# A change to a kernel

A Trainium2 kernel in raw Bass. Each change is traced through the code before it is run; then its result is given, and at the end why.

## The inputs

From the reference program:

~~~python
D_MODEL = 1024
BATCH = 1
SEQ = 512
DEPTH = 1
EPS = 1e-6
D_MIX = D_MODEL
HG_HEADS = 4
HG_DK = 128
HG_DV = 128
HG_WIDTH = HG_HEADS * HG_DV
HG_CHUNK = 64
NSA_HEADS = 8
NSA_KV_GROUPS = 2
NSA_HD = 64
NSA_WIDTH = NSA_HEADS * NSA_HD
NSA_KV = NSA_KV_GROUPS * NSA_HD
CMP_BLOCK = 32
CMP_STRIDE = 16
CMP_HIDDEN = 256
SEL_BLOCK = 64
N_SEL = 16
WINDOW = 512
Q_BLOCK = 128
ROPE_THETA = 10000.0
N_EXPERTS = 64
TOP_K = 8
N_GROUPS = 8
TOPK_GROUPS = 4
EXPERT_HIDDEN = 256
SHARED_HIDDEN = 256
ROUTED_SCALE = 2.5
EXPERT_BLOCK = 128
IN_SPLITS = (HG_WIDTH,) * 4 + (NSA_WIDTH,) + (NSA_KV,) * 6 + (3 * NSA_HEADS,)
IN_COLS = 4 * HG_WIDTH + NSA_WIDTH + 6 * NSA_KV + 3 * NSA_HEADS
DEPTH_2 = 2
HEAD_DIM = 64
N_Q_HEADS = 8
N_KV_HEADS = 2
ATTN_WIDTH = N_Q_HEADS * HEAD_DIM
KV_WIDTH = N_KV_HEADS * HEAD_DIM
LRU_HEADS = 4
LRU_WIDTH = LRU_HEADS * HEAD_DIM
CONV_GROUPS = 4
CONV_WIDTH = CONV_GROUPS * HEAD_DIM
MIX_WIDTH = ATTN_WIDTH + LRU_WIDTH + CONV_WIDTH
WINDOW_2 = 128
def setup_inputs(seed=0):
    out = dict(first_inputs(seed))
    for name, value in second_inputs(seed + 1).items():
        if name != "x":
            out[name + "_2"] = value
    return out
def setup_inputs(seed=0):
    import zlib
    import numpy as np
    out = dict(_drawn_inputs(seed))
    spreads = {}
    factors = {'norm1_g': 2.745,
     'hg_norm_g': 5.719,
     'cmp_pos_k': 8.0,
     'cmp_b1_k': 44.363,
     'cmp_b1_v': 43.662,
     'attn_sinks_2': 3.595,
     'lru_gate_a_b_2': 25.472,
     'lru_gate_x_b_2': 8.0,
     'g_final_2': 8.108,
     'cmp_pos_v': 6.705,
     'norm2_g': 3.924}
    for name, (base, spread) in spreads.items():
        noise = np.random.default_rng([zlib.crc32(name.encode()), seed]).standard_normal(out[name].shape)
        drawn = base * np.exp(spread * noise) if base else spread * noise
        out[name] = __import__('jax').numpy.asarray(drawn.astype(out[name].dtype))
    for name, factor in factors.items():
        out[name] = (out[name] * factor).astype(out[name].dtype)
    return out
~~~

## The kernel

This version passes the check below. Parts that the changes do not touch are left out, as marked.

~~~python
from contextlib import ExitStack, contextmanager
import numpy as np
import concourse.bass as bass
from concourse import mybir
F32 = mybir.dt.float32
F32R = mybir.dt.float32r
I32 = mybir.dt.int32
U32 = mybir.dt.uint32
BF16 = mybir.dt.bfloat16
ACT = mybir.ActivationFunctionType
ALU = mybir.AluOpType
AX = mybir.AxisListType
P = 128
S = 512
D = 1024
# ... lines 16 to 20 left out
E, TOPK, GROUPS, TOPG = 64, 8, 8, 4
EH = 256
# ... lines 23 to 25 left out
AHEAD = 6
FT = 22
# ... lines 28 to 49 left out
class Chain:
    def __init__(self, eng, sem, base=0):
        self.eng, self.sem, self.base, self.n = eng, sem, base, 0
    def __call__(self, ins):
        self.n += 1
        ins.then_inc(self.sem, 1)
        self.eng.wait_ge(self.sem, self.base + self.n)
def in_pairs(eng, n, body, first=0):
# ... lines 58 to 63 left out
class Modulation:
    CHUNK = 1024
    def __init__(self, k, w, at, row, b, out, wk, slots=2, name=""):
# ... lines 67 to 69 left out
        self.loaded = [k.sem(f"mod{name}_loaded{s}") for s in range(slots)]
        self.summed, self.finished = k.sem(f"mod{name}_rows_summed"), k.sem(f"mod{name}_finished")
# ... lines 72 to 95 left out
class Weights:
    def __init__(self, k):
        self.k, self.nc = k, k.nc
        self.raw, self.high, self.low = (k.sb(n, [P, 2, 2 * D], dt) for n, dt in (("raw", F32), ("high", F32R), ("low", F32R)))
        self.loaded = [k.sem(f"loaded{s}") for s in range(2)]
        self.high_done, self.low_done, self.used = k.sems("high_done low_done used")
# ... lines 102 to 111 left out
    def split_high(self, act, r, s):
# ... lines 113 to 116 left out
        self.nc.scalar.activation(self.high[:, q], self.raw[:, q], ACT.Copy).then_inc(self.high_done, 1)
    def split_low(self, dve, r, s):
        q = self.slot(s)
        dve.wait_ge(self.high_done, 2 * r + (s + self.base + 1))
        self.nc.vector.tensor_tensor(self.low[:, q], self.raw[:, q], self.high[:, q].bitcast(F32), ALU.subtract)\
# ... lines 122 to 131 left out
class Root:
    def __init__(self, k, g, scale, sq, ps, made, name="root"):
        self.k, self.nc, self.g, self.scale, self.sq, self.ps, self.made = k, k.nc, g, scale, sq, ps, made
        self.squared, self.paired, self.summed, self.logged, self.rooted = (
            k.sem(f"{name}_{x}") for x in ("squared", "paired", "summed", "logged", "rooted"))
# ... lines 137 to 161 left out
    def root(self, act):
        act.wait_ge(self.summed, 5)
        self.nc.scalar.activation(self.k.rstd[:], self.ps, ACT.Ln, bias=self.k.eps[:, 0:1], scale=1.0 / D).then_inc(self.logged, 1)
# ... lines 165 to 168 left out
class Apply:
    def __init__(self, k, xn, parts, shift):
        self.k, self.nc, self.xn, self.parts, self.shift = k, k.nc, xn, parts, shift
        self.xn_ready, self.high_done, self.low_done = k.sems("xn_ready h_high h_low")
    def multiply_first(self, pe, banks, part, idle):
        idle_products(self.k, pe, idle)
        mm, (high, low) = self.nc.tensor.matmul, self.parts
# ... lines 176 to 192 left out
    def vector(self, dve):
# ... lines 194 to 196 left out
        for n in range(KD):
            dve.wait_ge(self.high_done, n + 1)
            self.nc.vector.scalar_tensor_tensor(out=self.parts[1][:, n, :], in0=self.xn[n], scalar=self.shift[:, n:n + 1],
                                                in1=self.parts[0][:, n, :].bitcast(F32), op0=ALU.add, op1=ALU.subtract)\
                .then_inc(self.low_done, 1)
class ExpertWeights:
# ... lines 203 to 209 stand in the diff
    def load_up_half(self, sp, s, e, j):
        sp.dma_start(self.raw[:, s, j].rearrange("p (k n) -> p k n", k=KD // 2),
                     self.t["exp_gu"][bass.ds(e, 1), :, j * KD // 2:(j + 1) * KD // 2, :].rearrange("a p k n -> (a p) k n"))\
            .then_inc(self.up_in[s][j], 16)
    def load_up(self, sp, s, e):
        for j in range(2):
            self.load_up_half(sp, s, e, j)
    def load_down(self, sp, s, e):
        sp.dma_start(self.raw[:, s, 2].rearrange("p (k n) -> p k n", k=2),
                     self.t["exp_dn"][bass.ds(e, 1)].rearrange("a p k n -> (a p) k n")).then_inc(self.down_in[s], 16)
    def split_high(self, nc, act, r, s, j):
        act.wait_ge(self.up_in[s][j], 16 * (r + 1))
        nc.scalar.activation(self.high[:, j].rearrange("p k n -> p (k n)"), self.raw[:, s, j], ACT.Copy).then_inc(self.w_high, 1)
    def split_low(self, nc, dve, r, s, j):
        dve.wait_ge(self.w_high, 4 * r + 2 * s + j + 1)
        nc.vector.tensor_tensor(self.low[:, j].rearrange("p k n -> p (k n)"), self.raw[:, s, j],
                                self.high[:, j].rearrange("p k n -> p (k n)").bitcast(F32), ALU.subtract).then_inc(self.w_low, 1)
    def down_piece(self, s, j):
        return self.raw[:, s, 2, j * D:(j + 1) * D]
# ... lines 229 to 246 stand in the diff
        self.vals, self.late = k.sb("vals", [P, TT, 11, E], BF16), k.sb("late", [P, 2, TT, 11], BF16)
        self.sum = k.sb("sum", [P, TT, 11])
        self.block, self.is_here, self.of_block = k.sb("block", [P, TT, E]), k.sb("is_here", [P, TT, E], BF16), k.sb("of_block", [P, TT, 11, E], BF16)
        self.matrix = k.sb("matrix", [P, 2, TT, BLK], BF16)
        self.table = k.sb("table", [P, NBLK + AHEAD, 3])
        self.all, self.ends = k.sb("all", [P, BLK], BF16), k.sb("ends", [P, 9], BF16)
        self.picked, self.at = k.sb("picked", [P, TT, E]), k.sb("at", [P, TT * E + E])
        self.ps = k.psum("table", 1)
        self.here, self.found, self.compared, self.done, self.ready = (
            k.sem(n) for n in ("here", "found", "compared", "table_done", "table_ready"))
# ... lines 257 to 269 left out
    def compare(self, dve, r, s, at):
# ... lines 271 to 295 left out
class Kernel:
    def __init__(self, nc, t):
        self.nc, self.t = nc, t
        sb = nc.alloc_sbuf_tensor
# ... lines 300 to 310 left out
        self.c_row = sb("c_row", [P, D], F32)
        self.stages = 0
        self.h_rows = nc.dram_tensor("h_rows", (S, D), F32).ap()
        self.y_rows = nc.dram_tensor("y_rows", (S * TOPK, D), F32).ap()
# ... lines 315 to 320 left out
    def sem(self, name):
        return self.nc.alloc_semaphore(self.tag + name)
    def sems(self, names):
        return [self.sem(n) for n in names.split()]
    def sb(self, name, shape, dt=F32):
        return self.nc.alloc_sbuf_tensor(self.tag + name, shape, dt)
# ... lines 327 to 334 left out
    def start(self, next_w, first_row, second_row, row_ready):
        nc, t, w = self.nc, self.t, self.weights
        SLOTS, CH = 4, Modulation.CHUNK
        with self.stage("start"):
# ... lines 339 to 341 left out
            loaded, halves = [self.sem(f"loaded{s}") for s in range(SLOTS)], [self.sem(f"half{n}") for n in range(2 * SLOTS)]
            (vec_loaded, row_loaded, x_loaded, ones_done, there, c_ready, abs_done, lb_sub, lb_done, chain_s, summed) = self.sems(
                "vec_loaded row_loaded x_loaded ones_done there c_ready abs_done lb_sub lb_done chain summed")
            root = Root(self, self.v("norm1_g"), self.mod[:, 8:16], [sq[:, n, :] for n in range(KD)], ps[:, 1, :], there)
            with nc.Block() as block:
# ... lines 347 to 385 left out
                def _(dve):
                    chain, v, poly = Chain(dve, chain_s), nc.vector, self.decay
                    dve.wait_ge(vec_loaded, 16)
                    v.tensor_tensor(self.lb[:], self.v("lb0"), self.v("lb1"), ALU.subtract).then_inc(lb_sub, 1)
# ... lines 390 to 431 left out
    def parts(self, name):
        with self.nc.sbuf_tensor(f"h_high_{name}", [P, KD, S], F32R) as high, \
                self.nc.sbuf_tensor(f"h_low_{name}", [P, KD, S], F32R) as low:
            yield high, low
    def mm3(self, out, w, x, start, stop):
        mm = self.nc.tensor.matmul
        mm(out, w[0], x[0], start=start, stop=False)
        mm(out, w[0], x[1], start=False, stop=False)
        return mm(out, w[1], x[0], start=False, stop=stop)
    def feed_forward(self, layer, sub, then, beside=None, late=False):
        nc, m = self.nc, 24 * sub
        w_gu, w_dn = (self.t[f"ffn{1 + sub // 2}_{x}"][layer] for x in ("gu", "dn"))
        with nc.sbuf_tensor(f"sq_f{layer}{sub}", [P, KD, S], F32) as sq:
# ... lines 445 to 449 left out
    def gated_layer(self, h, sq, shift, gate, w_gu, w_dn, then, beside=None, late=False):
# ... lines 451 to 454 left out
        with self.stage("ffn"):
            with nc.sbuf_tensor(self.tag + "scratch", [P, 2 * FT, S], F32) as scratch:
# ... lines 457 to 459 left out
            half = self.sb("half", [P, KD])
# ... lines 461 to 467 left out
            gate_ps, silu_done, hid_done, hid_seen, hid_high_done, hid_low_done, half_done, out_done, added = self.sems(
                "gate_products silu_done hidden_done hidden_seen hidden_high_done hidden_low_done half_done out_done added")
            root = Root(self, next_g, next_scale, [sq[:, n, :] for n in range(KD)], ps[:, 0, :], added)
            if late:
                late_sum, late_sq = scratch[:, FT - 1, :], (scratch[:, FT - 2, :], scratch[:, 2 * FT - 2, :])
                late_rstd = sq[:, 0, :]
                late_squared, late_added, late_summed, late_logged, late_rooted, late_normed = self.sems(
                    "late_squared late_added late_summed late_logged late_rooted late_normed")
            with nc.Block() as block:
# ... lines 477 to 499 left out
                def _(pe):
# ... lines 501 to 511 left out
                    def up(r, s):
                        w.ready(pe, r, s)
                        pe.wait_ge(hid_done, 2 * r + s + 1)
                        for bank, sem in ((0, gate_ps), (1, w.used)):
                            for k in range(KD):
                                mm = up_piece(s, bank, k)
                            mm.then_inc(sem, 1)
                    def down_piece(r, s, a, n, **flags):
                        x = [t_[:, bass.ds(4 * r + 2 * s + a, 1), :].rearrange("p a t -> p (a t)") for t_ in (hid_high, hid_low)]
                        return self.mm3(ps[:, n, :], w.part(s, slice(a * D + n * P, a * D + (n + 1) * P)), x, **flags)
# ... lines 522 to 582 left out
                def _(act):
                    act.sem_inc(hid_low_done, 2)
                    def split(r, s):
                        w.split_high(act, r, s)
# ... lines 587 to 597 left out
                    def late_root():
# ... lines 599 to 602 left out
                        nc.scalar.activation(r, ps[:, 6, :], ACT.Ln, bias=self.eps[:, 0:1], scale=1.0 / D).then_inc(late_logged, 1)
# ... lines 604 to 620 left out
                def _(dve):
                    dve.sem_inc(hid_done, 2)
                    def split(r, s):
                        w.split_low(dve, r, s)
# ... lines 625 to 664 left out
                    nc.vector.tensor_scalar(half[:], gate, 0.5, None, ALU.mult).then_inc(half_done, 1)
# ... lines 666 to 679 left out
    def first_mixer(self):
        nc, t, xT = self.nc, self.t, self.xT
        with ExitStack() as ctx:
# ... lines 683 to 685 left out
            second_row, row_ready = self.sems("second_row row_ready")
            self.start([t["w_in"][n].rearrange("p k n -> p (k n)") for n in range(2)], first_row, second_row, row_ready)
            tile = lambda name, shape, dt=F32: ctx.enter_context(nc.sbuf_tensor(name, shape, dt))
            with nc.sbuf_tensor("first_high", [P, KD, S], F32R) as hh, nc.sbuf_tensor("first_low", [P, KD, S], F32R) as hl:
# ... lines 690 to 745 left out
            (tile_done, evacuated, misc_done, misc_free, small_loaded, chain_s, x_loaded, pos_added, wg_high, wg_low, con_loaded) = self.sems(
                "tile_done evacuated misc_done misc_free small_loaded chain x_loaded pos_added wg_high wg_low con_loaded")
            (f_done, k_done, mm_done, grown, levels_out, roped, pc_zeroed, cmp_scored, cmp_masked, cmp_exp, cmp_scaled, cmp_turned,
             cmp_copied, hid_done) = self.sems(
                "f_done k_done mm_done grown levels_out roped pc_zeroed cmp_scored cmp_masked cmp_exp cmp_scaled cmp_turned cmp_copied "
                "hid_done")
            v_zeroed = self.sem("v_zeroed")
            (scores, masked, topped, expd, scaled, turned, copied, products, out_high, out_low, rooted, normed, hg_out, hg_high,
             hg_low, out_used, out_done, added) = self.sems(
# ... lines 755 to 764 left out
            with nc.Block() as block:
# ... lines 766 to 811 left out
                def _(pe):
# ... lines 813 to 868 left out
                    def hidden(n, name, pieces):
# ... lines 870 to 1091 left out
                def _(act):
                    a = nc.scalar.activation
                    def split(n, tiles=0, outs=0):
                        act.wait_ge(w.loaded[n % 2], 16 * (n // 2 + 1))
                        if tiles:
                            act.wait_ge(tile_done, tiles)
                        if outs:
                            act.wait_ge(out_used, outs)
                        a(w.high[:, n % 2], w.raw[:, n % 2], ACT.Copy).then_inc(w.high_done, 1)
# ... lines 1101 to 1104 left out
                    def turned_tile(tile, name):
                        act.wait_ge(misc_done, misc[name] + 1)
                        a(proj[:, tile, :], bank(MISC), ACT.Copy).then_inc(misc_free, 1)
# ... lines 1108 to 1122 left out
                    def copy_misc(out, name, cols):
                        act.wait_ge(misc_done, misc[name] + 1)
                        a(out, bank(MISC)[:, 0:cols], ACT.Copy).then_inc(misc_free, 1)
# ... lines 1126 to 1128 left out
                    a(wgh[:], wg[:], ACT.Copy).then_inc(wg_high, 1)
# ... lines 1130 to 1186 left out
                    a(ptc[:].rearrange("p g c t -> p g (c t)"), ps[:, 5:7, :], ACT.Copy).then_inc(cmp_copied, 1)
# ... lines 1188 to 1201 left out
                    def copy(i):
# ... lines 1203 to 1206 left out
                        a(pt[:, 0:n], flat(ps[:, 4:6, :])[:, 0:n], ACT.Copy).then_inc(copied, 1)
                    def out_to_high(qt):
                        act.wait_ge(products, last_of[qt] + 1)
                        a(hh[:, 4:8, qt * P:(qt + 1) * P], bank(6).rearrange("p (j t) -> p j t", j=4), ACT.Copy).then_inc(out_high, 1)
# ... lines 1211 to 1215 left out
                    for i in range(ITEMS + 2):
# ... lines 1217 to 1233 left out
                        if i - 1 in RECURRENT:
                            hd = RECURRENT.index(i - 1)
                            act.wait_ge(hg_out, hd + 1)
                            a(hh[:, hd, :], q[:, hd, :], ACT.Copy).then_inc(hg_high, 1)
# ... lines 1238 to 1248 left out
                def _(dve):
                    v = nc.vector
                    chain = Chain(dve, chain_s)
                    def split(n):
                        if n - 1 in RAW:
                            dve.wait_ge(w.low_done, n)
                        dve.wait_ge(w.high_done, splits.index(n) + 1)
                        v.tensor_tensor(w.low[:, n % 2], w.raw[:, n % 2], w.high[:, n % 2].bitcast(F32), ALU.subtract)\
                            .then_inc(w.low_done, 1)
# ... lines 1258 to 1289 left out
                    def compressed_top():
# ... lines 1291 to 1299 left out
                        v.tensor_tensor(seen, seen, wide(ctop[:]), ALU.subtract).then_inc(cmp_masked, 1)
# ... lines 1301 to 1312 left out
                    v.tensor_tensor(wgl[:], wg[:], wgh[:].bitcast(F32), ALU.subtract).then_inc(wg_low, 1)
# ... lines 1314 to 1431 left out
                    def recurrent_low(hd):
                        dve.wait_ge(hg_high, hd + 1)
                        v.tensor_tensor(hl[:, hd, :], q[:, hd, :], hh[:, hd, :].bitcast(F32), ALU.subtract).then_inc(hg_low, 1)
# ... lines 1435 to 1467 left out
    def second_mixer(self, layer, then):
# ... lines 1469 to 1474 left out
        with ExitStack() as ctx:
# ... lines 1476 to 1479 left out
            with nc.sbuf_tensor(f"sq_2{layer}", [P, KD, S], F32) as sq:
# ... lines 1481 to 1498 left out
            (tile_done, evacuated, small_loaded, chain_s, out_done, added) = self.sems(
                "tile_done evacuated small_loaded chain out_done added")
            (v_turned, v_copied, scores, masked, topped, expd, scaled, turned, copied, products, out_high, out_low) = self.sems(
                "v_turned v_copied scores masked topped expd scaled turned copied products out_high out_low")
            (conv_done, gate_ps, gated, loga, tanh_done, decay_done, mult_in, rooted, hidden, hid_high, hid_low) = self.sems(
# ... lines 1504 to 1511 left out
            with nc.Block() as block:
# ... lines 1513 to 1523 left out
                def _(pe):
# ... lines 1525 to 1573 left out
                    def multiply(i):
# ... lines 1575 to 1578 left out
                        half = i % 2
# ... lines 1580 to 1642 left out
                def _(act):
                    a = nc.scalar.activation
                    def split(n):
                        if 2 <= n < SLABS + 2:
                            act.wait_ge(tile_done, 2 * n - 2)
                            act.sem_inc(w.used, 1)
                        w.split_high(act, 0, n)
# ... lines 1650 to 1659 left out
                    def copy(i):
# ... lines 1661 to 1663 left out
                        a(pt[:, 0:blocks(i), :], psT[:, 0:blocks(i), :], ACT.Copy).then_inc(copied, 1)
                    def out_to_high(qt):
                        act.wait_ge(products, 2 * qt + 2)
                        a(hh[:, 0:4, qt * P:(qt + 1) * P], psO.rearrange("p (j t) -> p j t", j=4), ACT.Copy).then_inc(out_high, 1)
                    def hid_to_high(src, k):
                        a(hh[:, k, :], src, ACT.Copy).then_inc(hid_high, 1)
# ... lines 1670 to 1678 left out
                    a(proj[:, 3, :], psT[:, 0, :], ACT.Copy).then_inc(v_copied, 1)
# ... lines 1680 to 1691 left out
                    for i in range(STEPS):
# ... lines 1693 to 1711 left out
                        if i == 5:
                            act.wait_ge(hidden, 1)
# ... lines 1714 to 1718 left out
                    for n in range(2):
                        act.wait_ge(hidden, 2 + n)
# ... lines 1721 to 1729 left out
                def _(dve):
                    v = nc.vector
                    chain = Chain(dve, chain_s)
                    def split(n):
                        w.split_low(dve, 0, n)
                    def find_top(i):
# ... lines 1736 to 1740 left out
                        n, half = blocks(i), i % 2
                        raw = psS.rearrange("p b (a n) -> p (b a) n", a=2)[:, :, 0:n * P]
                        v.tensor_tensor(seen(i), raw, bias[:, 4 * half:4 * half + 4, (2 - n) * P:2 * P], ALU.add).then_inc(masked, 1)
                        dve.wait_ge(masked, i + 1)
                        chain(v.tensor_reduce(four(top, i), seen(i), AX.X, ALU.max, negate=True))
                        chain(v.tensor_tensor(four(top, i), four(top, i), anti[:, 4 * half:4 * half + 4], ALU.min))
                        v.tensor_tensor(four(sunk, i), sink[:, 4 * half:4 * half + 4], four(top, i), ALU.add).then_inc(topped, 1)
# ... lines 1748 to 1753 left out
                    def out_to_low(qt):
                        dve.wait_ge(out_high, qt + 1)
                        part = lambda x: x[:, 0:4, qt * P:(qt + 1) * P]
                        v.tensor_tensor(part(hl), psO.rearrange("p (j t) -> p j t", j=4), part(hh).bitcast(F32), ALU.subtract)\
                            .then_inc(out_low, 1)
                    def hid_to_low(src, k):
                        dve.wait_ge(hid_high, k - 3)
                        v.tensor_tensor(hl[:, k, :], src, hh[:, k, :].bitcast(F32), ALU.subtract).then_inc(hid_low, 1)
# ... lines 1762 to 1791 left out
                    for i in range(STEPS):
# ... lines 1793 to 1810 left out
                        if i == 4:
                            split(7)
                            dve.wait_ge(evacuated, 10)
                            v.tensor_tensor(flat(th), flat(xc), proj[:, 8:10, :].rearrange("p n t -> p (n t)"), ALU.mult).then_inc(hidden, 1)
# ... lines 1815 to 1826 left out
                    for n in range(2):
                        dve.wait_ge(evacuated, 15 + n)
                        v.tensor_tensor(proj[:, 14 + n, :], proj[:, 14 + n, :], proj[:, 12 + n, :], ALU.mult).then_inc(hidden, 1)
# ... lines 1830 to 1846 left out
    def store(self):
        nc, xT = self.nc, self.xT
        with self.stage("store"):
            out = self.sb("out", [P, KD, S])
            normed, stored = self.sems("normed stored")
# ... lines 1852 to 1860 left out
                        sp.wait_ge(normed, n + 1)
                        sp.dma_start(self.t["out"][n * P:(n + 1) * P, :], out[:, n, :]).then_inc(stored, 16)
                    sp.wait_ge(stored, 16 * KD)
    def moe(self, expert_tiles, then):
        nc = self.nc
        with ExitStack() as ctx:
# ... lines 1867 to 1873 stand in the diff
                weights, tables = ExpertWeights(self, expert_tiles), Tables(self)
                weights.dn_high = dn_high
                block_expert, used_pairs = self.sb("block_expert", [1, P], I32), self.sb("used_pairs", [1, 1], I32)
                late_expert = self.sb("late_expert", [P, 1])
                xg = self.sb("xg", [P, 2, D])
                gathered = [self.sem(f"gathered{s}") for s in range(2)]
                self.route(hid, hT, wg, xg, gathered, late_expert, used_pairs, weights, tables)
                self.experts(hid, hT, wg, even, then, xg, gathered, late_expert, block_expert, used_pairs, weights, tables)
    def route(self, hid, hT, wg, xg, gathered, late_expert, used_pairs, weights, tables):
# ... lines 1883 to 1885 left out
        with self.stage("route"):
            xn = self.sb("xn", [P, 4, S])
            rows = weights.raw[:, 1, 0:2].rearrange("p j n -> p (j n)").rearrange("p (c n) -> p c n", c=TT)
# ... lines 1889 to 1899 left out
            (wr_loaded, shared_loaded, xn_ready, h_done, expert_logits, logits_out, token_logits, scored, chain_s, rows_turned, rows_copied,
             rows_stored, picked_s, places, constants, vals_done, up, silu_done, hidden, idx_ready, cleared, kept) = self.sems(
                "wr_loaded shared_loaded xn_ready h_done expert_logits logits_out token_logits scored chain rows_turned rows_copied "
                "rows_stored picked places constants vals_done up silu_done hidden idx_ready cleared kept")
            cut = lambda x: x[:].rearrange("p c e -> p (c e)")
            with nc.Block() as block:
                @block.sync
                def _(sp):
                    sp.dma_start(wr[:], t["router_w"]).then_inc(wr_loaded, 16)
                    sp.dma_start(wg[:], t["sh_gu"]).then_inc(shared_loaded, 16)
                    for j in range(2):
                        weights.load_up_half(sp, 0, 0, j)
# ... lines 1912 to 1914 left out
                    weights.load_down(sp, 0, 0)
                    weights.load_down(sp, 1, 1)
                    sp.wait_ge(rows_stored, 16 * TT)
                    weights.load_up(sp, 1, 1)
# ... lines 1919 to 1969 left out
                def _(act):
# ... lines 1971 to 1976 left out
                    a(logits[:], ps[:, LOGITS, :], ACT.Copy).then_inc(logits_out, 1)
                    act.wait_ge(token_logits, 1)
                    a(cut(score), ps[:, SCORES, 0:M], ACT.Sigmoid).then_inc(scored, 1)
                    for c in range(TT):
                        b = FOUR + 2 * (c % 2)
                        act.wait_ge(rows_turned, c + 1)
                        a(rows[:, c, :].rearrange("p (b n) -> p b n", b=2), ps[:, b:b + 2, :], ACT.Copy).then_inc(rows_copied, 1)
                    for j in range(2):
                        weights.split_high(nc, act, 0, 0, j)
# ... lines 1986 to 1988 left out
                    a(tables.at[:], ps[:, PLACES, 0:M + E], ACT.Copy).then_inc(kept, 1)
# ... lines 1990 to 2012 left out
                def _(dve):
# ... lines 2014 to 2054 left out
                    chain(v.tensor_tensor(tables.vals[:, :, 6, :], rank_at[:], picked512[:], ALU.subtract))
# ... lines 2056 to 2060 left out
                    for i in (7, 8):
                        chain(v.tensor_copy(tables.vals[:, :, i, :], w[:]))
                        chain(v.tensor_tensor(w[:], w[:], tables.vals[:, :, i, :], ALU.subtract))
# ... lines 2064 to 2070 left out
                    for n in range(2):
                        tables.compare(dve, 0, n, tables.vals[:, :, 0, n])
                    for n in range(2):
                        tables.read(dve, 0, n)
                    weights.split_low(nc, dve, 0, 0, 0)
                    dve.wait_ge(up, 2)
                    dve.wait_ge(silu_done, 1)
                    v.tensor_tensor(hid[:, 0, :], sg[:], ps[:, FOUR + 2, :], ALU.mult).then_inc(hidden, 1)
# ... lines 2079 to 2082 left out
    def experts(self, hid, hT, wg, even, then, xg, gathered, late_expert, block_expert, used_pairs, weights, tables):
        nc, xT, t, w = self.nc, self.xT, self.t, self.weights
# ... lines 2085 to 2087 left out
        FIRST = R_ALWAYS - AHEAD // 2
        H = KD // 2
        with self.stage("experts"):
            raw = weights.raw
            high, low = weights.high, weights.low
            with nc.sbuf_tensor(self.tag + "acc", [P, TT, D], F32) as acc:
                pass
# ... lines 2095 to 2102 stand in the diff
            eb, half, spare = (y[:, 0, 5 * E + i:5 * E + i + 1] for i in range(3))
            place, cnt = tables.at[:, 0:TT * E].rearrange("p (c e) -> p c e", e=E), tables.at[:, TT * E:]
            psX, psG, psH, psY = self.psum("x", 2), self.psum("g", 2), self.psum("h", 1), self.psum("y", 2)
            stored = [self.sem(f"stored{s}") for s in range(2)]
            (idx_ready, out_idx_ready, x_turned, x_high, x_low, gu_done, silu_done, hid_done, h_turned, h_high, h_low,
             y_high, y_free, idx_seen, y_seen, experts_out, back, chain_s, late_found) = self.sems(
                "idx_ready out_idx_ready x_turned x_high x_low gu_done silu_done hid_done h_turned h_high h_low y_high y_free idx_seen y_seen experts_out back chain late_found")
            w_low, y_done = weights.w_low, weights.y_done
# ... lines 2111 to 2113 left out
            red = hsum[:].rearrange("p (c t) -> p c t", c=2)
# ... lines 2115 to 2126 left out
            out_banks = ((psX[:, 0, :], psX[:, 1, :]), (psG[:, 0, :], psG[:, 1, :]), (psH[:, 0, :], tables.ps[:, 0, :]),
                         (psY[:, 0, :], psY[:, 1, :]))
            out = lambda c, n: out_banks[c][n // 4][:, (n % 4) * P:(n % 4 + 1) * P]
            cols = lambda c: slice(c * P, (c + 1) * P)
            row_in = [[self.sem(f"row{j}_{c}") for c in range(TT)] for j in range(TOPK)]
            all_stored, wd_loaded, summed, turned, added, up_done, up_silu, hidden_done = self.sems(
                "all_stored wd_loaded summed turned added shared_up shared_silu shared_hidden")
            gain_s, gain_done, weighed, reduced, totals, logged, pre_s = self.sems("gain_s gain_done weighed reduced totals logged pre_s")
            def used(eng):
                eng.wait_ge(late_found, 1)
                return eng.value_load(used_pairs[0:1, 0:1], min_val=R_ALWAYS, max_val=R)
            def pipelined(eng, steps, late_steps=None, start=0, between=None, after=None):
                with eng.Fori(start, FIRST) as r:
# ... lines 2140 to 2142 left out
                pairs = used(eng)
                def late(r, between=None):
                    for s in range(2):
                        for ahead, step in late_steps or steps:
# ... lines 2147 to 2152 left out
                            else:
                                with eng.If(r + on < pairs):
                                    step(r + on, q)
                with eng.Fori(FIRST, R_ALWAYS - (1 if between else 0)) as r:
# ... lines 2157 to 2159 left out
                with eng.If(pairs > R_ALWAYS):
                    with eng.Fori(R_ALWAYS, R) as r:
                        with eng.If(r < pairs):
                            late(r)
            with nc.Block() as block:
                @block.sync
                def _(sp):
                    def up(r, s, e):
                        weights.wait_up(sp, r, s)
                        weights.load_up(sp, s, e)
                    def down(r, s, e):
                        weights.wait_down(sp, r, s)
                        weights.load_down(sp, s, e)
# ... lines 2173 to 2215 left out
                    for c in range(TT):
                        sp.wait_ge(y_done, E - 1 + c // 2)
# ... lines 2218 to 2231 left out
                def _(pool):
# ... lines 2233 to 2241 left out
                    def scatter(r, s):
# ... lines 2243 to 2248 left out
                        pool.wait_ge(y_high, n + 2)
# ... lines 2250 to 2281 left out
                def _(pe):
# ... lines 2283 to 2291 left out
                    def gate_up(r, s):
                        n = 2 * r + s
                        pe.wait_ge(x_low, n + 2)
                        for j in range(2):
                            pe.wait_ge(w_low, 2 * n + j + 1)
                            for k in range(H):
                                c = slice((H * j + k) * P, (H * j + k + 1) * P)
                                mm = self.mm3(psG[:, s, :], (xh[:, s, c], xl[:, s, c]), (high[:, j, k, :], low[:, j, k, :]),
                                              start=j == k == 0, stop=j == 1 and k == H - 1)
                            mm.then_inc(gu_done, 1)
                    def turn_h(r, s):
                        pe.wait_ge(hid_done, 2 * r + s + 1)
                        for k in range(2):
                            mm = nc.tensor.transpose(psH[:, 0, k * P:(k + 1) * P], sg[:, s, k * P:(k + 1) * P], ident)
# ... lines 2306 to 2320 stand in the diff
                    def late_table(r, s):
                        tables.multiply(pe, r, s, lambda c: tables.late[:, s, c, 1:10])
                    for n in range(2):
                        turn_x(0, n)
                    table(1, 0)
                    gate_up(0, 0)
                    table(1, 1)
                    for s in range(2):
                        if s == 1:
                            pe.wait_ge(late_found, 1)
                            nc.tensor.matmul(psH[0:1, 0, 0:P], late_expert[:], ident, start=True, stop=True).then_inc(experts_out, 1)
# ... lines 2332 to 2345 left out
                    pipelined(pe, steps + [(AHEAD, table)], steps + [(AHEAD, late_table)], start=1, between=lambda: shared_up(0), after=turn_h)
# ... lines 2347 to 2387 left out
                def _(act):
                    act.sem_inc(y_high, 1)
                    def split(r, s, j):
                        n = 2 * r + s
                        if isinstance(n, int) and n == 0:
                            return
                        act.wait_ge(gu_done, 2 * n + j - 1)
                        weights.split_high(nc, act, r, s, j)
                    def silu(r, s):
                        act.wait_ge(gu_done, 4 * r + 2 * s + 2)
                        nc.scalar.activation(sg[:, s, :], psG[:, s, 0:EH], ACT.Silu).then_inc(silu_done, 1)
# ... lines 2399 to 2405 stand in the diff
                    def copy_y(r, s):
                        n = 2 * r + s
                        act.wait_ge(y_done, n + 1)
                        act.wait_ge(y_free, n + 1)
                        nc.scalar.activation(y[:, s, :].rearrange("p (b n) -> p b n", b=2), psY[:], ACT.Identity, scale=tables.scale(n))\
                            .then_inc(y_high, 1)
                    copy_x(0, 0)
                    copy_x(0, 1)
# ... lines 2414 to 2420 left out
                    def split_down(r, s):
                        weights.split_down_high(nc, act, r, s)
                    for s in range(2):
                        split_down(0, s)
# ... lines 2425 to 2427 left out
                        copy_x(1, s)
                        split(1, s, 1)
                        copy_y(0, s)
                    pipelined(act, [(0, split_down), (0, copy_h), (2, lambda r, s: split(r, s, 0)), (1, silu), (2, copy_x),
# ... lines 2432 to 2439 left out
                    def root(i, src, at):
                        act.wait_ge(totals, i + 1)
                        r = self.rstd[:, at]
                        a(r, src, ACT.Ln, bias=eps2[:, 0:1], scale=1.0 / D).then_inc(logged, 1)
                        act.wait_ge(logged, i + 1)
                        a(r, r, ACT.Exp, scale=-0.5)
                    for c in range(TT):
# ... lines 2447 to 2450 left out
                        for n in range(KD):
                            if c == LAST and n == 4:
                                root(0, psX[:, 0, 0:LAST * P], slice(0, LAST * P))
# ... lines 2454 to 2457 left out
                def _(dve):
                    dve.sem_inc(x_low, 1)
                    v, chain = nc.vector, Chain(dve, chain_s)
                    def find_late_blocks():
# ... lines 2462 to 2466 left out
                        chain(v.tensor_tensor(first[:], incl[:], nb[:], ALU.subtract))
# ... lines 2468 to 2471 left out
                        chain(v.tensor_scalar(half[:], incl[:, E - 1:E], 0.5, float(E // 2), ALU.mult, ALU.add))
                        chain(v.scalar_tensor_tensor(out=rest[:], in0=self.c("pairs"), scalar=half[:], in1=self.ones[:, 0:NBLK // 2],
# ... lines 2474 to 2485 left out
                        chain(v.scalar_tensor_tensor(out=part[:], in0=expert_order[:], scalar=1.0, in1=part[:], op0=ALU.is_ge, op1=ALU.mult))
                        chain(v.tensor_tensor(tables.block[:], part[:], tables.picked[:], ALU.mult))
                        dve.sem_inc(late_found, 1)
                    def split(r, s, j):
                        weights.split_low(nc, dve, r, s, j)
                    def hidden(r, s):
# ... lines 2492 to 2502 stand in the diff
                        nc.vector.tensor_tensor(half(xl), psX[:], half(xh).bitcast(F32), ALU.subtract).then_inc(x_low, 1)
                    def compare(r, s):
                        tables.compare(dve, r, s, tables.vals[:, :, 0, bass.ds(2 * r + s, 1)].rearrange("p c a -> p (c a)"))
                    def compare_late(r, s):
                        tables.find_late(dve, r, s)
                        tables.compare(dve, r, s, tables.late[:, s, :, 10])
# ... lines 2509 to 2515 stand in the diff
                    for n in range(2):
                        compare(1, n)
                    copy_x(0, 1)
                    read(1, 0)
                    find_late_blocks()
                    split(0, 1, 0)
                    hidden(0, 0)
                    read(1, 1)
                    compare(2, 0)
                    split(0, 1, 1)
                    place_late_pairs()
                    for s in range(2):
                        if s == 1:
                            dve.wait_ge(experts_out, 1)
                            v.tensor_copy(block_expert[:], psH[0:1, 0, 0:P]).then_inc(back, 1)
                        split_down(0, s)
                        split(1, s, 0)
                        hidden((s + 1) // 2, (s + 1) % 2)
                        low_h(0, s)
                        copy_x(1, s)
                        read(2 + s, 0)
                        compare(2 + s, 1)
                        split(1, s, 1)
                        read(2 + s, 1)
                        if s == 0:
                            compare(3, 0)
                    pipelined(dve, steps(compare), steps(compare_late), start=1)
# ... lines 2543 to 2633 left out
PAIRS_2 = [4 * g + 2 * half + a for half in range(2) for g in range(2) for a in range(2)]
PAIRED = np.concatenate([np.arange(64) + 64 * (4 * g + j) for j in range(4) for g in range(2)])
def layout(i):
# ... lines 2637 to 2641 left out
    by_row = lambda w: np.ascontiguousarray(w.T).reshape(-1, P, D)
    a = {"xT": np.ascontiguousarray(i["x"][0].T), "w_ada": by_row(i["w_ada"][0]), "w_in": pair_groups(fm),
         "c_row": np.ascontiguousarray(np.broadcast_to(i["c"], (P, D))), "c_row_2": np.ascontiguousarray(np.broadcast_to(i["c_2"], (P, D))),
# ... lines 2645 to 2663 left out
    cut = lambda x: [x[:, at[n]:at[n + 1]] for n in range(8)]
# ... lines 2665 to 2698 left out
        k.weights = Weights(k)
# ... lines 2700 to 2726 left out
~~~

## The check

Each version is built for the chip and then run in the instruction-level simulator with its race detector on. The run must end, and the outputs must be finite and agree with the reference within bounds. A version can fail by a data race, a semaphore race, a deadlock, NaN or inf, wrong values, a read of memory that it has not written, or a refusal by the build. The simulator fills memory that was never written with NaN and refuses most reads of bytes that still belong to an earlier tile.

## Change 1, to the kernel above

~~~diff
--- before.py
+++ after.py
@@ -203,7 +203,7 @@
     def __init__(self, k, tiles):
         self.t = k.t
         self.raw, self.high, self.low = tiles
-        self.d_high, self.d_low = k.sem("d_high"), [k.sem(f"d_low{j}") for j in range(2)]
+        self.d_high, self.d_low = k.sems("d_high d_low")
         self.up_in = [[k.sem(f"up{j}_loaded{s}") for j in range(2)] for s in range(2)]
         self.down_in = [k.sem(f"down_loaded{s}") for s in range(2)]
         self.w_high, self.w_low, self.y_done = k.sems("w_high w_low y_done")
@@ -229,18 +229,15 @@
     def split_down_high(self, nc, act, r, s):
         act.wait_ge(self.down_in[s], 16 * (r + 1))
         act.wait_ge(self.y_done, 2 * r + s)
-        for j in range(2):
-            nc.scalar.activation(self.dn_high[:, j, :], self.down_piece(s, j), ACT.Copy).then_inc(self.d_high, 1)
-    def split_down_low(self, engine, eng, r, s, j):
-        eng.wait_ge(self.d_high, 4 * r + 2 * s + j + 1)
-        eng.wait_ge(self.y_done, 2 * r + s)
-        engine.tensor_tensor(self.dn_low[:, j, :], self.down_piece(s, j), self.dn_high[:, j, :].bitcast(F32), ALU.subtract)\
-            .then_inc(self.d_low[j], 1)
+        nc.scalar.activation(self.dn_high[:], self.down_piece(s, 0), ACT.Copy).then_inc(self.d_high, 1)
+    def split_down_low(self, nc, dve, r, s):
+        dve.wait_ge(self.d_high, 2 * r + s + 1)
+        dve.wait_ge(self.y_done, 2 * r + s)
+        nc.vector.tensor_tensor(self.dn_low[:], self.down_piece(s, 0), self.dn_high[:].bitcast(F32), ALU.subtract).then_inc(self.d_low, 1)
     def wait_up(self, sp, r, s):
         sp.wait_ge(self.w_low, 4 * r + 2 * s - 2)
     def wait_down(self, sp, r, s):
-        for j in range(2):
-            sp.wait_ge(self.d_low[j], 2 * r + s - 1)
+        sp.wait_ge(self.y_done, 2 * r + s - 1)
 class Tables:
     def __init__(self, k):
         self.k, self.nc = k, k.nc
@@ -1867,7 +1864,7 @@
             tile = lambda name, shape, dt=F32: ctx.enter_context(nc.sbuf_tensor(name, shape, dt))
             even = tile("even_rows", [P, TOPK, D])
             hid, hT = tile("shared_hid", [P, 2, S]), tile("hT", [P, KD, S])
-            with nc.sbuf_tensor("expert_dn_high", [P, 2, D], F32R) as dn_high:
+            with nc.sbuf_tensor("expert_dn_high", [P, D], F32R) as dn_high:
                 pass
             wg = tile("shared_wg", [P, 4, KD, P])
             with self.stage("weights"):
@@ -2095,8 +2092,8 @@
             xh, xl = self.sb("xh", [P, 2, D], F32R), self.sb("xl", [P, 2, D], F32R)
             idx, out_idx = ([self.sb(f"{name}{s}", [P, 1], U32) for s in range(2)] for name in ("idx", "out_idx"))
             sg = self.rstd[:].rearrange("p (s n) -> p s n", s=2)
-            ht, hsum, y = self.sb("ht", [P, 2, EH], F32R), self.sb("sums", [P, EH]), self.sb("y", [P, 2, D])
-            weights.dn_low = self.sb("dn_low", [P, 2, D], F32R)
+            ht, hk, hsum, y = self.sb("ht", [P, 2, P], F32R), self.sb("hk", [P, P]), self.sb("sums", [P, EH]), self.sb("y", [P, 2, D])
+            weights.dn_low = self.sb("dn_low", [P, D], F32R)
             expert_order, part = (y[:, 1, i * TT * E:(i + 1) * TT * E].rearrange("p (c e) -> p c e", e=E) for i in range(2))
             nb, incl, first, junk, rest = (y[:, 0, i * E:(i + 1) * E] for i in range(5))
             rest = rest[:, 0:NBLK // 2]
@@ -2306,15 +2303,17 @@
                         mm.then_inc(h_turned, 1)
                     def down(r, s):
                         n = 2 * r + s
+                        pe.wait_ge(h_high, 2 * n + 2)
+                        pe.wait_ge(weights.down_in[s], 16 * (r + 1))
+                        pe.wait_ge(y_high, n + 1)
+                        cut = lambda half: slice(half * S, (half + 1) * S)
+                        for half in range(2):
+                            nc.tensor.matmul(psY[:, half, :], hk[:], weights.down_piece(s, 1)[:, cut(half)], start=True, stop=False)
                         pe.wait_ge(h_low, n + 1)
-                        pe.wait_ge(y_high, n + 1)
-                        for k in range(2):
-                            pe.wait_ge(weights.d_low[k], n + 1)
-                            c = slice(k * P, (k + 1) * P)
-                            for half in range(2):
-                                o = slice(half * S, (half + 1) * S)
-                                mm = self.mm3(psY[:, half, :], (ht[:, 0, c], ht[:, 1, c]), (weights.dn_high[:, k, o], weights.dn_low[:, k, o]),
-                                              start=k == 0, stop=k == 1)
+                        pe.wait_ge(weights.d_low, n + 1)
+                        for half in range(2):
+                            mm = self.mm3(psY[:, half, :], (ht[:, 0, :], ht[:, 1, :]),
+                                          (weights.dn_high[:, cut(half)], weights.dn_low[:, cut(half)]), start=False, stop=True)
                         mm.then_inc(y_done, 1)
                     def table(r, s):
                         tables.multiply(pe, r, s, lambda c: tables.vals[:, c, 1:10, bass.ds(2 * r + s, 1)].rearrange("p q a -> p (q a)"))
@@ -2399,7 +2398,8 @@
                     def copy_h(r, s):
                         act.wait_ge(h_turned, 2 * r + s + 1)
                         act.wait_ge(y_done, 2 * r + s)
-                        nc.scalar.activation(ht[:, 0, :], psH[:, 0, 0:EH], ACT.Copy).then_inc(h_high, 1)
+                        nc.scalar.activation(ht[:, 0, :], psH[:, 0, 0:P], ACT.Copy).then_inc(h_high, 1)
+                        nc.scalar.activation(hk[:], psH[:, 0, P:EH], ACT.Copy).then_inc(h_high, 1)
                     def copy_x(r, s):
                         act.wait_ge(x_turned, 2 * r + s + 1)
                         nc.scalar.activation(xh[:, s, :].rearrange("p (b n) -> p b n", b=2), psX[:], ACT.Copy).then_inc(x_high, 1)
@@ -2492,11 +2492,10 @@
                         dve.wait_ge(silu_done, 2 * r + s + 1)
                         nc.vector.tensor_tensor(sg[:, s, :], sg[:, s, :], psG[:, s, EH:2 * EH], ALU.mult).then_inc(hid_done, 1)
                     def low_h(r, s):
-                        dve.wait_ge(h_high, 2 * r + s + 1)
-                        nc.vector.tensor_tensor(ht[:, 1, :], psH[:, 0, 0:EH], ht[:, 0, :].bitcast(F32), ALU.subtract).then_inc(h_low, 1)
+                        dve.wait_ge(h_high, 4 * r + 2 * s + 2)
+                        nc.vector.tensor_tensor(ht[:, 1, :], psH[:, 0, 0:P], ht[:, 0, :].bitcast(F32), ALU.subtract).then_inc(h_low, 1)
                     def split_down(r, s):
-                        for j in range(2):
-                            weights.split_down_low(nc.vector, dve, r, s, j)
+                        weights.split_down_low(nc, dve, r, s)
                     def copy_x(r, s):
                         dve.wait_ge(x_high, 2 * r + s + 1)
                         half = lambda x: x[:, s, :].rearrange("p (b n) -> p b n", b=2)
@@ -2509,7 +2508,7 @@
                     def read(r, s):
                         tables.read(dve, r, s)
                     def steps(compare):
-                        return [(0, low_h), (0, split_down), (2, lambda r, s: split(r, s, 0)), (AHEAD, compare), (1, hidden), (2, copy_x),
+                        return [(0, split_down), (0, low_h), (2, lambda r, s: split(r, s, 0)), (AHEAD, compare), (1, hidden), (2, copy_x),
                                 (2, lambda r, s: split(r, s, 1)), (AHEAD, read)]
                     split(0, 0, 1)
                     copy_x(0, 0)
~~~

### Trace

1. The hunks in order.
   - `d_low` becomes one semaphore, as `d_high` already was.
   - `split_down_high` makes one copy, piece 0, into `dn_high` [P, D]. `split_down_low` makes one subtract into `dn_low` [P, D].
   - `wait_down` waits on `y_done` where it waited on both `d_low`.
   - `expert_dn_high` shrinks from 8 KiB to 4 KiB per partition.
   - `ht` goes to [P, 2, P], `hk` [P, P] F32 is new, `dn_low` goes to [P, D].
   - `down` on the PE takes K piece 1 as a plain product of `hk` and raw weights, then piece 0 by `mm3`.
   - `copy_h` makes two copies, with two `h_high` increments per block.
   - `low_h` waits for the pair and handles 128 columns. DVE `split_down` is one call.
   - The DVE list puts `split_down` before `low_h`.

2. Counts, with n = 2r+s. `d_high` rises once per block and DVE waits `2 * r + s + 1`: block 0 waits 1, block 1 waits 2, block 7 waits 8. `d_low` rises once and PE waits `n + 1`: same values. `h_high` rises twice. PE waits `2 * n + 2` and DVE waits `4 * r + 2 * s + 2`, which is also 2n+2: 2, 4, and 16 for block 7. Both need exactly the block's two copies, so they agree.

3. Is the arithmetic the same product? The hidden rows are 256 = two K pieces. `psH[:, 0, 0:P]` goes to `ht[:, 0, :]` and its remainder to `ht[:, 1, :]`. `psH[:, 0, P:EH]` goes to `hk`. `down_piece(s, 0)` is raw columns 0:1024 of part 2, and `down_piece(s, 1)` is 1024:2048. The old code paired column cut k with piece k, and the new code pairs `ht` with piece 0 and `hk` with piece 1. That matches. Piece 1 is in full fp32, no less precise than three rounded products.

4. Accumulation flags. For half 0, bank `psY[:, 0, :]` gets one matmul with `start=True, stop=False`, and half 1 does the same in bank 1. Then `mm3(..., start=False, stop=True)` gives three products per bank with start False throughout and stop on the last. Each start belongs to its own bank, and the Trainium skill's PSUM page says a first matmul clears the bits of only the bank it writes. Each output is 512 fp32, exactly one 2 KiB bank. No group loses its partial sum.

5. Operands. `hk` is `self.sb("hk", [P, P])`, F32 by default. The raw tile is an input of ACT Copy into F32R and is subtracted against `.bitcast(F32)`, so it is used as F32. Its allocation is not printed in the diff, but every printed use treats it as F32. The pairs are F32 with F32 and F32R with F32R, never mixed within one matmul. Shapes: lhsT [128, 128], rhs [128, 512]. The output views of `dn_high[:]` and `dn_low[:]` are [P, 1024], equal to the pieces. Legal.

6. Who orders raw piece 1 for the PE? It waits `weights.down_in[s], 16 * (r + 1)`. For block 2 (r=1, s=0) that is 32, the second load of slot 0. Could the next load of the slot disturb the count or bytes? `wait_down` for block n needs `y_done >= n-1`, so blocks 0 to n-2 are multiplied. Block 4 waits 3, after PE finished block 2 and so after its wait for 32. The last matmul of `down` carries `y_done`, and matmuls complete in program order per the Trainium skill's TensorE page, so the raw reads are covered.

7. Do the ACT and DVE reads of raw piece 0 remain covered now that `d_low` is not waited on by SP? PE waits `d_low >= n+1` before the block's `y_done`. DVE waited `d_high` before that, and the subtract is the increment carrier. So `y_done` implies both reads. Closed through `pe.wait_ge(weights.d_low, n + 1)`.

8. Single-buffered `hk`. ACT writes block n after `act.wait_ge(y_done, 2 * r + s)`, so PE's read for n-1 is finished. PE reads after 2n+2. `ht` is the same: DVE's rewrite for n follows `h_high` 2n+2, itself after `y_done >= n`. `dn_high` and `dn_low` keep their `y_done` waits. No overlap.

9. PSUM bank of `psH`: could ACT's second copy meet DVE's `low_h` in the same bank? DVE waits for both increments, so its read comes after both ACT reads. PE's next `turn_h` rewrites the bank; PE passes `down` of the block only after `h_high` 2n+2 and `h_low` n+1. The relative place of `turn_h` in the list is unprinted but unchanged, and `down` waits for every reader. `psY` is first written after `y_high >= n+1`. With the initial `sem_inc(y_high, 1)` that is the copy of block n-1, which releases both banks.

10. Aliasing. `dn_high` is allocated and its scope closed, with `wg` next, so it lies over the front of `wg`. Formerly it covered 8 KiB (`wg[:, 0:2]`), now 4 KiB, a subset, written no earlier than piece 0 was. `acc` overlays `xh` and `xl` (16 KiB = 8 + 8), declared before the altered line, so it does not move. `ht`+`hk` take 1.5 KiB against 2 KiB, and `dn_low` is 4 KiB less. Space only shrinks. Views such as `expert_order` and `eb` are taken through `y` by name and follow its shift.

11. Does the DVE reorder make a cycle? `split_down(n)` waits `y_done >= n`, which needs `low_h(n-1)`, a trip earlier, and `d_high`, from ACT's first step of the trip. ACT's step needs load n, which needs `y_done >= n-1`. Then `low_h(n)` needs `copy_h(n)`, after ACT's `split_down(n)` and needing no DVE `split_down(n)`. It goes forward.

12. Does SP's later release make a cycle? The load of block 2 now waits for block 0's `y_done`. PE needs `low_h(0, 0)` for that. In the DVE prologue `split(1, s, 0)` stands before `low_h(0, s)`, so block 2's up half 0 must already be loaded. If SP issued `down(1, 0, ...)` before `up(1, 0, ...)`, SP would wait on `y_done` 1 for ever. The previous `d_low` wait had no such dependence, because `split_down(0, 0)` precedes `split(1, 0, 0)`. The deciding SP lines, 2173 to 2215, are left out. Only the definitions are printed.

13. The next case: load of block 3 waits `y_done >= 2`. Block 1 needs `copy_y(0, 0)`, after `split(1, 0, 1)` on ACT, and `low_h(0, 1)`, after `split(1, 1, 0)`. That means up loads of blocks 2 and 3. In the steady trip n the order is `split_down`, `low_h`, then the up split of n+2, so y_done of n needs ups only to n+1 from ACT and DVE. An SP that loads up before down for the same block satisfies all of it. The up slot frees at `w_low >= 2`, earlier than the down slot, so that order is the natural one; it is not visible.

14. Weighing. All printed counts, lifetimes, banks and shapes close. The riskiest new access is PE's direct read of raw piece 1, closed by `down_in` on one side and by `sp.wait_ge(self.y_done, 2 * r + s - 1)` on the other. The one residue is a possible SP prologue order giving a hang, which no printed line shows. The forecast is a pass.

Verdict before the run: it passes the check (chance of passing: 82 in 100).

### Result

The version passed the check. It also gave the right result on a Trainium2 chip.

## Why change 1 passed

A near version failed with a data race:

~~~text
PsumBankConflict: PSUM bank conflict (core 0): DVE READ(experts7_h_psum) and the earlier Activation READ(experts7_h_psum) both use PSUM bank 5, partitions 0-31, and nothing orders them: the earlier instruction is Activation instruction #246 and engine DVE is only synchronized with Activation instructions through #245.
Prior Instruction I-5566 : ACT Activation out=[dt.float32@experts7_hk_set:[[128, 128], [1, 128]]] in=[dt.float32@experts7_h_psum_set+128:[[512, 128], [1, 128]], 0, 1, 0] func=ActivationFunctionType.Copy  update:S[experts7_h_high]++1
[cut]
~~~

From that version to this one:

~~~diff
--- before.py
+++ after.py
@@ -2493,5 +2493,5 @@
                         nc.vector.tensor_tensor(sg[:, s, :], sg[:, s, :], psG[:, s, EH:2 * EH], ALU.mult).then_inc(hid_done, 1)
                     def low_h(r, s):
-                        dve.wait_ge(h_high, 4 * r + 2 * s + 1)
+                        dve.wait_ge(h_high, 4 * r + 2 * s + 2)
                         nc.vector.tensor_tensor(ht[:, 1, :], psH[:, 0, 0:P], ht[:, 0, :].bitcast(F32), ALU.subtract).then_inc(h_low, 1)
                     def split_down(r, s):
@@ -2509,5 +2509,5 @@
                         tables.read(dve, r, s)
                     def steps(compare):
-                        return [(0, low_h), (0, split_down), (2, lambda r, s: split(r, s, 0)), (AHEAD, compare), (1, hidden), (2, copy_x),
+                        return [(0, split_down), (0, low_h), (2, lambda r, s: split(r, s, 0)), (AHEAD, compare), (1, hidden), (2, copy_x),
                                 (2, lambda r, s: split(r, s, 1)), (AHEAD, read)]
                     split(0, 0, 1)
~~~

The tightest place is `psH`, whose 256 columns lie in one PSUM bank. `copy_h` now reads it twice, columns 0:P into `ht[:, 0, :]` and columns P:EH into `hk[:]`, each with `.then_inc(h_high, 1)`. `low_h` needs only the first copy's data, but it reads the bank that the second copy is still reading. `dve.wait_ge(h_high, 4 * r + 2 * s + 2)` equals 2n+2 for block n, so both ACT reads have finished.

The near version waited `4 * r + 2 * s + 1`: 1 for block 0, where 2 copies are issued. Its message names the pair. The prior ACT instruction #246 writes `experts7_hk_set` from `experts7_h_psum_set+128`, and DVE is synchronized only through #245, which is likely the `ht` copy. The bank is 5, and both accesses are reads at disjoint columns.

The deciding rule is in the message and in the Trainium skill's PSUM page: two engines may not use one bank and quadrant at once, reads included. The passing kernel before the change had one copy and one increment, so its wait for `2 * r + s + 1` covered every ACT read. Moving `split_down` before `low_h` orders nothing against the `hk` copy, because its waits are on `d_high` and `y_done`; the swap alone was not run.

The trace in hindsight. The forecast was right. Step 9 decided it: DVE waits for both increments, so its bank read follows both ACT reads; step 2 supplies the count 2n+2. Step 14 ranked PE's direct read of raw piece 1 as riskiest, while the near run broke at the `psH` bank that step 9 closes. Steps 12 and 13 rested on the left-out SP lines for the order of up and down loads; the passing run settles that no hang arises there in the simulator, and the given chip run came out right. Step 9 also left the place of `turn_h` unprinted.

To carry over. When one evacuation of a PSUM bank is split into two copies on one engine, check that another engine's wait before reading that bank counts both copies, even when it needs only the first copy's data and all accesses are reads.
